# A change to a kernel

A Trainium2 kernel in Tile. Each change is traced through the code before it is run; then its result is given, and at the end why.

## The inputs

From the reference program:

~~~python
D_MODEL = 1024
BATCH = 1
SEQ = 1024
DEPTH = 2
CHUNK = 64
SB_BLOCK = 128
EPS = 1e-6
GLA_HEADS = 4
GLA_HEAD_K = 64
GLA_HEAD_V = 128
GLA_DK = GLA_HEADS * GLA_HEAD_K
GLA_DV = GLA_HEADS * GLA_HEAD_V
GLA_GATE_RANK = 16
GLA_GATE_NORMALIZER = 16.0
SB_HEADS = 8
SB_HEAD_DIM = 64
SB_D = SB_HEADS * SB_HEAD_DIM
MIX_WIDTH = GLA_DV + SB_D
IN_WIDTH = 2 * GLA_DK + 2 * GLA_DV + GLA_GATE_RANK + 3 * SB_D
CONV_WIDTH = 31
D_FF = -(-8 * D_MODEL // (3 * 256)) * 256
N_EVEN = (DEPTH + 1) // 2
N_ODD = DEPTH // 2
kernel_name = "hybrid_gla_stickbreaking_conformer_trunk"
_drawn_inputs = setup_inputs
def setup_inputs(seed: int = 0) -> dict:
    key = jax.random.key(seed)
    ks = iter(jax.random.split(key, 32))
    def nrm(shape, scale):
        return jax.random.normal(next(ks), shape, jnp.float32) * scale
    def gain(shape):
        return 1.0 + nrm(shape, 0.05)
    return {
        "x": nrm((BATCH, SEQ, D_MODEL), 1.0),
        "mix_norm": gain((DEPTH, D_MODEL)),
        "ffn_norm": gain((DEPTH, D_MODEL)),
        "hy_w_in": nrm((N_EVEN, D_MODEL, IN_WIDTH), D_MODEL ** -0.5),
        "hy_w_gate2": nrm((N_EVEN, GLA_GATE_RANK, GLA_DK), GLA_GATE_RANK ** -0.5),
        "hy_b_gate": nrm((N_EVEN, GLA_DK), 0.1),
        "hy_gla_norm": gain((N_EVEN, GLA_HEAD_V)),
        "hy_sb_q_norm": gain((N_EVEN, SB_HEAD_DIM)),
        "hy_sb_k_norm": gain((N_EVEN, SB_HEAD_DIM)),
        "hy_w_out": nrm((N_EVEN, MIX_WIDTH, D_MODEL), MIX_WIDTH ** -0.5),
        "cv_w_pw1": nrm((N_ODD, D_MODEL, 2 * D_MODEL), D_MODEL ** -0.5),
        "cv_b_pw1": nrm((N_ODD, 2 * D_MODEL), 0.02),
        "cv_w_dw": nrm((N_ODD, CONV_WIDTH, D_MODEL), CONV_WIDTH ** -0.5),
        "cv_b_dw": nrm((N_ODD, D_MODEL), 0.02),
        "cv_ln_g": gain((N_ODD, D_MODEL)),
        "cv_ln_b": nrm((N_ODD, D_MODEL), 0.02),
        "cv_w_pw2": nrm((N_ODD, D_MODEL, D_MODEL), D_MODEL ** -0.5),
        "cv_b_pw2": nrm((N_ODD, D_MODEL), 0.02),
        "ffn_w_gate": nrm((DEPTH, D_MODEL, D_FF), D_MODEL ** -0.5),
        "ffn_w_up": nrm((DEPTH, D_MODEL, D_FF), D_MODEL ** -0.5),
        "ffn_w_down": nrm((DEPTH, D_FF, D_MODEL), D_FF ** -0.5),
    }
def setup_inputs(seed=0):
    import zlib
    import numpy as np
    out = dict(_drawn_inputs(seed))
    spreads = {}
    factors = {'hy_b_gate': 2.747,
     'hy_sb_q_norm': 5.062,
     'hy_sb_k_norm': 5.589,
     'cv_b_pw1': 5.86,
     'cv_b_dw': 3.184,
     'cv_ln_b': 6.247,
     'cv_b_pw2': 3.855,
     'hy_gla_norm': 2.747,
     'cv_ln_g': 2.872}
    for name, (base, spread) in spreads.items():
        noise = np.random.default_rng([zlib.crc32(name.encode()), seed]).standard_normal(out[name].shape)
        drawn = base * np.exp(spread * noise) if base else spread * noise
        out[name] = __import__('jax').numpy.asarray(drawn.astype(out[name].dtype))
    for name, factor in factors.items():
        out[name] = (out[name] * factor).astype(out[name].dtype)
    return out
~~~

## The kernel

This version passes the check below. Parts that the changes do not touch are left out, as marked.

~~~python
from contextlib import ExitStack
import concourse.bass as bass
import concourse.tile as tile
from concourse import mybir
from concourse.masks import make_identity
from concourse._compat import with_exitstack
F32 = mybir.dt.float32
F32R = mybir.dt.float32r
I32 = mybir.dt.int32
BF16 = mybir.dt.bfloat16
AF = mybir.ActivationFunctionType
ALU = mybir.AluOpType
DVE = mybir.EngineType.DVE
PSUM = bass.MemoryType.PSUM
DRAM = bass.MemoryType.DRAM
P = 128
D = 1024
T = 1024
NK = D // P
NT = T // P
# ... lines 21 to 27 stand in the diff
LN_EXP_SET = 6
SIGMOID_SET = 2
BACC = dict(dynamic_dma_scratch_size=1024)
def r32(ap):
    return ap.bitcast(F32)
@with_exitstack
def trunk(ctx, tc, x, mix_norm, ffn_norm, hy_w_in, hy_w_gate2, hy_b_gate, hy_gla_norm,
          hy_sb_q_norm, hy_sb_k_norm, hy_w_out, cv_w_pw1, cv_b_pw1, cv_w_dw, cv_b_dw,
          cv_ln_g, cv_ln_b, cv_w_pw2, cv_b_pw2, ffn_w_gate, ffn_w_up, ffn_w_down, out):
# ... lines 37 to 39 left out
    const = ctx.enter_context(tc.tile_pool(name="const", bufs=1))
    hold = ctx.enter_context(tc.tile_pool(name="hold", bufs=1))
    dram = ctx.enter_context(tc.tile_pool(name="dram", bufs=1, space=DRAM))
    ident = const.tile([P, P], F32, name="ident")
    make_identity(nc, ident)
# ... lines 45 to 65 left out
    mixg = [va[:, 8 * l:8 * l + 8] for l in range(2)]
    gq, gk, g_gla, b_gate = va[:, 16:17], va[:, 17:18], va[:, 18:19], va[:, 19:21]
    ffng = [vb[:, 8 * l:8 * l + 8] for l in range(2)]
    b_pw1, b_dw, ln_g, ln_b = vb[:, 16:32], vb[:, 32:40], vb[:, 40:48], vb[:, 48:56]
    def split(hi, lo, src, scale=None, eng=None):
        if scale is None:
            nc.scalar.copy(hi, src)
            (eng or nc.vector).tensor_sub(lo, src, r32(hi))
        else:
            nc.scalar.mul(hi, src, scale)
            nc.vector.scalar_tensor_tensor(lo, src, scale, r32(hi), op0=ALU.mult, op1=ALU.subtract)
    small = ctx.enter_context(tc.tile_pool(name="small", bufs=2))
    weights_es = ctx.enter_context(ExitStack())
    raw_p = weights_es.enter_context(tc.tile_pool(name="raw", bufs=2))
    ws_p = weights_es.enter_context(tc.tile_pool(name="ws", bufs=8))
# ... lines 81 to 88 left out
        for _ in range(3):
# ... lines 90 to 94 left out
    def h_tile(name):
        return hold.tile([P, NK, TH], F32R, name=name, tag="h", bufs=4)
    ACT2, BOTH = [nc.scalar.mul] * 2, [nc.scalar.mul, nc.vector.tensor_scalar_mul]
    def norm_stats(xt, junk, name):
        ss = small.tile([P, 8], F32, name=f"ss_{name}", tag="ss")
        s4 = small.tile([P, 4], F32, name=f"s4_{name}", tag="s4")
        rs = small.tile([P, 4], F32, name=f"rs_{name}", tag="rs")
        for i in range(4):
            for j in range(2):
                nc.scalar.activation(junk[i][j], xt[i][:, 512 * j:512 * j + 512], AF.Square,
                                     accum_out=ss[:, 4 * j + i:4 * j + i + 1])
        nc.vector.tensor_add(s4, ss[:, 0:4], ss[:, 4:8])
        inv_sqrt(rs, s4, 1.0 / D, name)
        return rs
# ... lines 109 to 113 left out
        hi, lo = h_tile(f"hh_{name}"), h_tile(f"hl_{name}")
# ... lines 115 to 120 left out
    def load_cols(w, c0, name, n=256):
        raw = raw_p.tile([P, NK, n], F32, name=f"raw_{name}", tag="raw")
        nc.sync.dma_start(raw, w[:, c0:c0 + n].rearrange("(k p) c -> p k c", p=P))
        return raw
    def load_rows(w, r0, n, j, name):
        raw = raw_p.tile([P, n, 512], F32, name=f"raw_{name}", tag="raw")
        nc.sync.dma_start(raw, w[r0:r0 + P * n, 512 * j:512 * j + 512].rearrange("(k p) c -> p k c", p=P))
        return raw
    def parts(raw_ap, name, shape=(P, NK, P)):
        hi = ws_p.tile(list(shape), F32R, name=f"wh_{name}", tag="ws")
        lo = ws_p.tile(list(shape), F32R, name=f"wl_{name}", tag="ws")
        split(hi, lo, raw_ap, eng=weight_engine[0])
        return hi, lo
    weight_engine = [nc.vector]
    def interleave(main, filler):
        res, done = [], 0
        for i, step in enumerate(main):
            res.append(step)
            n = (len(filler) * (i + 1)) // len(main)
            res += filler[done:n]
            done = n
        return res
    marks = []
    def run(steps):
        ready = [s for s in steps if isinstance(s, tuple)]
        got = {}
        def fetch():
            if ready:
                s = ready.pop(0)
                got[id(s)] = s[0]()
        fetch()
        for s in steps:
            if isinstance(s, tuple):
                w = got.pop(id(s))
                fetch()
                s[1](w)
                marks.append(next(i for i in reversed(nc.cur_bb.bb.instructions) if i.engine == DVE))
            else:
                s()
    def mm3(ps, sh, sl, mh, ml, first, last, **kw):
        nc.tensor.matmul(ps, sh, mh, start=first, stop=False, **kw)
        nc.tensor.matmul(ps, sh, ml, start=False, stop=False, **kw)
        nc.tensor.matmul(ps, sl, mh, start=False, stop=last, **kw)
    def down(w, r0, acts, xt, tiles, ps, tag, j, name):
        n = len(acts)
        def weights():
            raw = load_rows(w, r0, n, j, f"{name}{j}")
            wts = []
            for q in range(0, n, 2):
                m = min(2, n - q)
                hi, lo = parts(raw[:, q:q + m, :], f"{name}{j}{q}", (P, m, 512))
                wts += [(hi[:, e, :], lo[:, e, :]) for e in range(m)]
            return wts
        def body(wts):
            cs = slice(512 * j, 512 * j + 512)
            for i in tiles:
                po = ps.tile([P, 512], F32, name=f"po_{i}_{j}", tag=tag)
                for q in range(n):
                    ah, al = acts[q]()(i)
                    mm3(po, ah, al, *wts[q], q == 0, q == n - 1)
                nc.vector.tensor_add(xt[i][:, cs], xt[i][:, cs], po)
# ... lines 182 to 206 stand in the diff
                            mm3(pm, w[0][:, k, :], w[1][:, k, :], hT()[0][:, k, :], hT()[1][:, k, :],
                                k == 0, k == k0 + 3, skip_group_check=True)
# ... lines 209 to 215 stand in the diff
                prod = pr[1]
            else:
                sigmoid(s, pr[0])
                nc.vector.tensor_mul(s, s, pr[0])
                prod = s
            nc.vector.tensor_mul(prod, s, pr[1])
# ... lines 222 to 237 stand in the diff
                          mybir.DependencyInfo(mybir.DependencyClass.NoSync, mybir.DependencyReason.DATA),
                          reason="activation tables")
    table, users = [], []
    def load_set(set_id):
        ld = nc.scalar.add_instruction(mybir.InstLoadActFuncSet(
            name=nc.get_next_instruction_name(), engine=mybir.EngineType.Activation, act_func_set_id=set_id,
            ins=[], outs=[])).ins
        for i in users + table:
            behind(ld, i)
        users.clear()
        table[:] = [ld]
    def act_in_set(*a, **k):
        i = nc.scalar.activation(*a, **k).ins
        for ld in table:
            behind(i, ld)
        users.append(i)
# ... lines 254 to 256 left out
    dr = lambda name, shape: dram.tile(shape, F32, name=name)
    sr_d = dr("sr_d", [4, P, T])
    gq_d = dr("gq_d", [P, 2, T])
    ke_d = dr("ke_d", [P, 2, T])
    gv_d = dr("gv_d", [T, 512])
    q_d = dr("q_d", [4, P, T])
# ... lines 263 to 269 stand in the diff
            t = x_tile(f"xr{i}")[:, 0:D]
            nc.sync.dma_start(t, xin[i * P:(i + 1) * P, :])
            xres[i] = t
    def out_project(h, ps, ft):
        oT = []
        def load(g):
            if not oT:
                oT.extend((h_tile(f"oTh{h}"), h_tile(f"oTl{h}")))
            for c in range(4 * g, 4 * g + 4):
                o = ft(f"ot{c}{h}")
                nc.sync.dma_start(o, o_d[c, :, TH * h:TH * h + TH])
                split(oT[0][:, c, :], oT[1][:, c, :], o)
        res = []
        for g in (1, 0):
            acts = [lambda c=c: lambda i: (oT[0][:, c, sub(i)], oT[1][:, c, sub(i)]) for c in range(4 * g, 4 * g + 4)]
            res.append(lambda g=g: load(g))
            res += [down(hy_w_out[0], 512 * g, acts, xres, range(4 * h, 4 * h + 4), ps, "b", j, f"wo{g}{h}")
                    for j in range(2)]
        return res
    with ExitStack() as es:
        ftp = es.enter_context(tc.tile_pool(name="ft1", bufs=5))
        tp = es.enter_context(tc.tile_pool(name="t1", bufs=8))
        bcp = es.enter_context(tc.tile_pool(name="bc1", bufs=6))
        wtp = es.enter_context(tc.tile_pool(name="wt1", bufs=2))
        gp = es.enter_context(tc.tile_pool(name="g1", bufs=1))
        psp = es.enter_context(tc.tile_pool(name="ps1", bufs=1, space=PSUM))
        class Ps:
            BUFS = {"a": 2, "b": 2, "zw": 3, "o": 1}
            def tile(self, shape, dt, name, tag):
                return psp.tile(shape, dt, name=name, tag=tag, bufs=self.BUFS[tag])
        ps = Ps()
        psum = lambda tag, name: ps.tile([P, 512], F32, name, tag)
        ft = lambda name: ftp.tile([P, 512], F32, name=name, tag="ft")
# ... lines 303 to 334 left out
        hT = []
# ... lines 336 to 341 left out
            def weights():
                raw = load_cols(w_in, c0, f"{name}{h}")
                return [parts(raw[:, :, P * c:P * c + P], f"{name}{h}{c}") for c in range(2)]
            def body(ws):
                for c, w in enumerate(ws):
                    pm = psum("a", f"pm_{name}_{c}{h}")
                    for k in range(NK):
                        mm3(pm, w[0][:, k, :], w[1][:, k, :], hT[h][0][:, k, :], hT[h][1][:, k, :],
                            k == 0, k == NK - 1)
                    consume(c, pm)
# ... lines 352 to 410 left out
            def weights():
                raw = load_cols(w_in, 512 + 256 * c, f"gv{c}{h}")
                return [parts(raw[:, 4 * kk:4 * kk + 4, :], f"gv{c}{h}{kk}", (P, 4, 256)) for kk in range(2)]
            def body(ws):
                for i in range(4 * h, 4 * h + 4):
                    pm = psum("a", f"pm_gv{c}{i}")[:, 0:256]
                    hh, hl = hT[i // 4]
                    for k in range(NK):
                        wh, wl = ws[k // 4]
                        mm3(pm, hh[:, k, sub(i)], hl[:, k, sub(i)], wh[:, k % 4, :], wl[:, k % 4, :],
                            k == 0, k == NK - 1)
                    vt = ft(f"gv_{c}{i}")[:, 0:256]
                    nc.scalar.copy(vt, pm)
                    nc.sync.dma_start(gv_d[P * i:P * i + P, 256 * c:256 * c + 256], vt)
# ... lines 425 to 596 left out
        def gla_tile(i):
# ... lines 598 to 618 left out
            for n in range(2):
                pu = psum(gt[n], f"pu{i}{n}")
                rw = slice(64 * n, 64 * n + 64)
                for c in range(2):
                    cs = slice(256 * c, 256 * c + 256)
                    ks = slice(P * c, P * c + P)
# ... lines 625 to 632 left out
            on = gp.tile([P, 512], F32, name=f"on{i}", tag="on", bufs=4)
            gla_o[i] = on
            for c in range(2):
                po = psum(gt[2], f"pgo{i}{c}")
# ... lines 637 to 644 left out
        def gla_out(i):
            on = gla_o[i]
            tk = slice(P * i, P * i + P)
            ss = gp.tile([P, 4], F32, name=f"gss{i}", tag="gss", bufs=2)
# ... lines 649 to 652 left out
            rs = gp.tile([P, 4], F32, name=f"grs{i}", tag="grs", bufs=2)
            inv_sqrt(rs, ss, 1.0 / P, f"g{i}")
            nc.vector.tensor_mul(on.rearrange("p (h v) -> p h v", h=4), on.rearrange("p (h v) -> p h v", h=4),
                                 rs.unsqueeze(2).to_broadcast([P, 4, P]))
            sr = t_tile(f"ssr{i}")
            nc.sync.dma_start(sr.rearrange("p (c t) -> p c t", c=4), sr_d[:, :, tk].rearrange("c p t -> p c t"))
            pt = psum("zw", f"pot{i}")
            for hd in range(4):
                nc.tensor.transpose(pt[:, P * hd:P * hd + P], on[:, P * hd:P * hd + P], ident)
            nc.vector.scalar_tensor_tensor(sr, pt, g_gla, sr, op0=ALU.mult, op1=ALU.mult)
# ... lines 663 to 669 left out
        def ffn_in():
            xn = [x_tile(f"xn_f0{i}") for i in range(4)]
            xn = [[t[:, 0:512], t[:, 512:D]] for t in xn]
            hf.extend(norm_half(xres[0:4], xn, norm_stats(xres[0:4], xn, "f00"), ffng[0], ps, ["b"], "f00",
                                BOTH))
        hf = []
        act = lambda name: x_tile(name, F32R)[:, 0:T]
        def first(f):
            def run_first():
                with tc.high_priority(2000):
                    f()
            return run_first
# ... lines 682 to 688 stand in the diff
        lx0, lxa = (lambda: load_x(0)), (lambda: xa.append(load_xa(1)))
        norm1 = lambda: input_norm(1, input_stats(1))
        q, k, v, gv, r = [[[f(p2, h) for h in range(2)] for p2 in range(2)]
                          for f in (sb_q, lambda p2, h: sb_k(p2, h), sb_v, gla_v, gate_r)]
# ... lines 693 to 698 left out
        first_mul = list(last_mul)
        run([q[0][0], lxa, load_columns, k[0][0], norm1, q[1][0], k[1][0], (gate_weights, gla_gate), v[0][0],
             use_sigmoid] + a0[:2] + [v[1][0]] + a0[2:4] + [gkk[0]] + a0[4:6] + [gqq[0]] + a0[6:8] + [gv[0][0]]
            + a0[8:10] + [gv[1][0]] + g0[:1] + a0[10:12] + [r[0][0]] + g0[1:2] + a0[12:14] + [r[1][0]] + g0[2:3]
# ... lines 703 to 722 stand in the diff
        u_pairs = lambda name: [[u_tile(f"{name}{i}{j}")[:, 0:512] for j in range(2)] for i in range(4)]
        def norm(h, gcol, name):
# ... lines 725 to 732 stand in the diff
            nc.sync.dma_start(wr[0:TAPS, :], cv_w_dw[0, :, 512 * hh:512 * hh + 512])
            pw = ps.tile([P, 512], F32, name=f"pwd{hh}", tag="n")
            for k in range(4):
                nc.tensor.transpose(pw[:, 32 * k:32 * k + TAPS], wr[0:TAPS, P * k:P * k + P], ident[0:TAPS, 0:TAPS])
            nc.vector.tensor_copy(wd[:, 4 * hh:4 * hh + 4, 0:TAPS],
                                  pw[:, 0:P].rearrange("p (k j) -> p k j", j=32)[:, :, 0:TAPS])
        halo = cp.tile([P, NK, TAPS - 1], F32, name="halo")
        us = {}
        def pw1_steps(h, hT):
            raws = {}
            def weights(c):
                if c % 2 == 0:
                    for t in range(2):
                        raws[t] = load_cols(cv_w_pw1[0], D * t + P * c, f"p{c}{t}{h}")
                return [parts(raws[t][:, :, P * (c % 2):P * (c % 2) + P], f"p{c}{t}{h}") for t in range(2)]
            def chunk(c, ws):
                u = u_tile(f"u{c}{h}")
# ... lines 750 to 755 left out
                for t, w in enumerate(ws):
                    pm = ps.tile([P, 512], F32, name=f"pp{c}{h}{t}", tag="a")
                    for k in range(NK):
                        mm3(pm, w[0][:, k, :], w[1][:, k, :], hT()[0][:, k, :], hT()[1][:, k, :], k == 0, k == NK - 1)
                    pr.append(pm)
                sg = ft(f"sg{c}{h}")
                nc.scalar.activation(sg, pr[1], AF.Sigmoid, bias=b_pw1[:, NK + c:NK + c + 1])
                nc.vector.scalar_tensor_tensor(u[:, TAPS - 1:], pr[0], b_pw1[:, c:c + 1], sg,
                                               op0=ALU.add, op1=ALU.mult)
                if h == 0:
                    nc.gpsimd.tensor_copy(halo[:, c, :], u[:, TH:TH + TAPS - 1])
            return [(lambda c=c: weights(c), lambda ws, c=c: chunk(c, ws)) for c in range(NK)]
        cT, sums = {}, {}
        def conv_steps(h, chunks, on_pool=()):
            def piece(c, j0, j1):
                u = us[h, c]
                if j0 == 0:
                    cT[h, c] = cvp.tile([P, TH], F32, name=f"cv{h}{c}", tag="cv")
                    sums[h, c] = cT[h, c] if c in on_pool else ps.tile([P, TH], F32, name=f"cs{h}{c}", tag="cv")
                acc = sums[h, c]
                for j in range(j0, j1):
                    tap, w = u[:, j:j + TH], wd[:, c, j:j + 1]
# ... lines 778 to 781 left out
                            m = cvp.tile([P, TH], F32, name=f"tap{h}{c}{j}", tag="tap", bufs=2)
# ... lines 783 to 793 left out
        def layer_norm(h, res):
            xn = {}
            def stats(i):
# ... lines 797 to 800 left out
                mv, rs, nb = lv[:, 0:2], lv[:, 2:3], lv[:, 3:4]
                pl = []
                for j in range(2):
                    pt = ps.tile([P, 512], F32, name=f"plt{h}{i}{j}", tag="n")
                    for k in range(4):
                        nc.tensor.transpose(pt[:, sub(k)], cT[h, 4 * j + k][:, sub(i)], ident)
                    nc.vector.bn_stats(bst[:, j, :], pt)
                    pl.append(pt)
                nc.vector.bn_aggr(mv, bst)
                inv_sqrt(rs, mv[:, 1:2], 1.0, f"l{h}{i}")
                nc.vector.scalar_tensor_tensor(nb, mv[:, 0:1], -1.0, rs, op0=ALU.mult, op1=ALU.mult)
                for j in range(2):
                    nc.scalar.activation(xn[i][j], pl[j], AF.Identity, scale=rs, bias=nb)
            def swish(k):
                if k == 0:
                    res.extend((h_tile(f"sh{h}"), h_tile(f"sl{h}")))
                pt = ps.tile([P, 512], F32, name=f"pls{h}{k}", tag="n")
                for i in range(4):
                    nc.tensor.transpose(pt[:, sub(i)], xn[i][k // 4][:, sub(k)], ident)
                s = ft(f"ls{h}{k}")
                nc.scalar.activation(s, pt, AF.Silu, scale=ln_g[:, k:k + 1], bias=ln_b[:, k:k + 1])
                split(res[0][:, k, :], res[1][:, k, :], s)
            return [lambda i=i: stats(i) for i in range(4)] + [lambda k=k: swish(k) for k in range(NK)]
        def pw2(h, sT):
            res = []
            for g in range(2):
                acts = [lambda k=k: lambda i: (sT[0][:, k, sub(i)], sT[1][:, k, sub(i)])
                        for k in range(4 * g, 4 * g + 4)]
                res += [down(cv_w_pw2[0], 512 * g, acts, xres, range(4 * h, 4 * h + 4), ps, "b", j, f"q{g}{h}")
                        for j in range(2)]
            return res
        def add_bias(h):
            bb = act(f"bb{h}").bitcast(F32)
# ... lines 834 to 1002 stand in the diff
_INS = ['x', 'mix_norm', 'ffn_norm', 'hy_w_in', 'hy_w_gate2', 'hy_b_gate', 'hy_gla_norm', 'hy_sb_q_norm',
        'hy_sb_k_norm', 'hy_w_out', 'cv_w_pw1', 'cv_b_pw1', 'cv_w_dw', 'cv_b_dw', 'cv_ln_g', 'cv_ln_b',
        'cv_w_pw2', 'cv_b_pw2', 'ffn_w_gate', 'ffn_w_up', 'ffn_w_down']
def kernel(**inputs):
# ... lines 1007 to 1011 left out
    for name in _INS:
        a = _np.ascontiguousarray(inputs[name])
        arrays[f"in_{name}_dram"] = a
        args.append(nc.dram_tensor(f"in_{name}_dram", a.shape, mybir.dt.from_np(a.dtype), kind="ExternalInput").ap())
    args.append(nc.dram_tensor("out_0_dram", (1, T, D), F32, kind="ExternalOutput").ap())
# ... lines 1017 to 1020 left out
~~~

## The check

Each version is built for the chip and then run in the instruction-level simulator with its race detector on. The run must end, and the outputs must be finite and agree with the reference within bounds. A version can fail by a data race, a semaphore race, a deadlock, NaN or inf, wrong values, a read of memory that it has not written, or a refusal by the build. The simulator fills memory that was never written with NaN and refuses most reads of bytes that still belong to an earlier tile. Tile gives a tile its slot at its first write; tiles of one tag take their slots in the order in which the code first writes them, while other ready work may be reordered; a deadlock over slots is found when the kernel is built. The race detector takes semaphore waits and drains, with what follows from them, as order. Queue order serves between TensorE's matmuls and transposes, except in the row-tile case below; on another engine it does not order a compute instruction's write after an earlier compute instruction's read, whatever the distance. It also counts as data races, when nothing orders them, two engines on one PSUM bank and 32-partition quadrant, reads included; two matmuls from different row tiles of one tiling mode into one bank and quadrant; and two Pool instructions in which different Q7 cores both read or both write the same 16 partitions, the cores being counted from each operand's start partition. A wait on an engine's compute instruction covers its earlier compute instructions. Most reads of SBUF or PSUM bytes last written under another tensor's name are refused, padding included.

## Change 1, to the kernel above

~~~diff
--- before.py
+++ after.py
@@ -21,7 +21,7 @@
 TH = T // 2
 DFF = 2816
 NF = DFF // P
-NP = NF // 2
+NPS = (7, NF // 2)
 EPS = 1e-6
 TAPS = 31
 MASKED = -1e30
@@ -182,25 +182,27 @@
         return weights, body
     def sub(i):
         return slice(P * (i % 4), P * (i % 4) + P)
-    def ffn_steps(l, h, hT, xt, ps, ft, act, use_silu, group, last=NF, early=None):
+    def ffn_steps(l, h, hT, xt, ps, ft, act, use_silu, groups, keep=None):
         raws, acts = {}, {}
+        order = [f for g in groups for f in g]
         def weights(f):
-            if f % 2 == 0:
-                n = P * min(2, last - f)
-                raws["g"] = load_cols(ffn_w_gate[l], P * f, f"g{l}{f}{h}", n)
-                raws["u"] = load_cols(ffn_w_up[l], P * f, f"u{l}{f}{h}", n)
-            c0 = P * (f % 2)
-            return [parts(raws[t][:, :, c0:c0 + P], f"{t}{l}_{f}_{h}") for t in ("g", "u")]
+            if f not in raws:
+                n = 2 if f + 1 in order else 1
+                pair = {t: load_cols(w[l], P * f, f"{t}{l}{f}{h}", n * P) for t, w in (("g", ffn_w_gate), ("u", ffn_w_up))}
+                for c in range(n):
+                    raws[f + c] = {t: pair[t][:, :, P * c:P * c + P] for t in pair}
+            return [parts(raws[f][t], f"{t}{l}_{f}_{h}") for t in ("g", "u")]
         def chunk(f, ws):
             nm = f"{l}_{f}_{h}"
+            kept = keep is not None and f < NPS[l]
             pr = []
             for t, w in zip(("g", "u"), ws):
                 pr.append(ps.tile([P, 512], F32, name=f"p{t}{nm}", tag="a"))
-                if early is None:
+                if not kept:
                     for k in range(NK):
                         mm3(pr[-1], w[0][:, k, :], w[1][:, k, :], hT()[0][:, k, :], hT()[1][:, k, :],
                             k == 0, k == NK - 1)
-            if early is not None:
+            if kept:
                 for k0 in (0, 4):
                     for t, (pm, w) in enumerate(zip(pr, ws)):
                         for k in range(k0, k0 + 4):
@@ -209,7 +211,7 @@
                         if k0 == 0:
                             m1 = ft(f"m{t}{nm}")
                             nc.scalar.copy(m1, pm)
-                            nc.sync.dma_start(early[t, f], m1)
+                            nc.sync.dma_start(keep[t, f], m1)
             s = ft(f"s{nm}")
             if use_silu:
                 nc.scalar.activation(s, pr[0], AF.Silu)
@@ -222,16 +224,14 @@
             at = act(f"a{nm}")
             split(at[:, 0:TH], at[:, TH:T], prod)
             acts[f] = lambda i: (at[:, sub(i)], at[:, TH + P * (i % 4):TH + P * (i % 4) + P])
-        steps, late, f = [], [], 0
-        while f < last:
-            n = min(group, last - f)
-            for c in range(f, f + n):
+        steps, late = [], []
+        for g in groups:
+            for q, c in enumerate(g):
                 steps.append((lambda c=c: weights(c), lambda ws, c=c: chunk(c, ws)))
-                if c == f + 1:
+                if q == min(1, len(g) - 1):
                     steps += late
-            late = [down(ffn_w_down[l], P * f, [lambda c=c: acts[c] for c in range(f, f + n)], xt,
-                         range(4 * h, 4 * h + 4), ps, "b", j, f"d{l}_{f}_{h}") for j in range(2)]
-            f += n
+            late = [down(ffn_w_down[l], P * g[0], [lambda c=c: acts[c] for c in g], xt,
+                         range(4 * h, 4 * h + 4), ps, "b", j, f"d{l}_{g[0]}_{h}") for j in range(2)]
         return steps + late
     def behind(later, earlier):
         tc.add_manual_dep(later, earlier.name,
@@ -263,7 +263,7 @@
     k_d = dr("k_d", [4, P, T])
     v_d = dr("v_d", [4, P, NT, P])
     o_d = dr("o_d", [8, P, T])
-    m1_d = dr("m1_d", [2, NP, P, TH])
+    m1_d = [dr(f"m1_d{l}", [2, NPS[l], P, TH]) for l in range(2)]
     xres = [None] * NT
     def load_x(h):
         for i in range(4 * h, 4 * h + 4):
@@ -682,7 +682,8 @@
         a0, a1, g0, g1, o0, o1 = [[first(s) for s in f(h)] for f in (sb_steps, gla_steps, gla_out_steps)
                                   for h in range(2)]
         w0 = out_project(0, ps, lambda name: bcp.tile([P, T], F32, name=name, tag="bc")[:, 0:512])
-        f0 = ffn_steps(0, 0, lambda: hf, xres, ps, ft, act, False, 2)
+        f0 = ffn_steps(0, 0, lambda: hf, xres, ps, ft, act, False,
+                       [[0, 1], [2, 3], [4, 5], [6], [14, 15], [16, 17], [18]], m1_d[0])
         input_norm(0, input_stats(0))
         use_ln_exp = lambda: load_set(LN_EXP_SET)
         use_sigmoid = lambda: load_set(SIGMOID_SET)
@@ -703,20 +704,186 @@
             + a0[14:] + [q[0][1]] + g0[3:] + [v[0][1]] + o0[:2] + [q[1][1]] + o0[2:] + [v[1][1], gkk[1], lx0]
             + w0[0:1] + [gqq[1]] + w0[1:3] + [use_ln_exp, k[0][1], k[1][1], use_sigmoid] + w0[3:4] + [gv[0][1]]
             + w0[4:] + [gv[1][1], r[0][1], r[1][1]]
-            + a1[:2] + [ffn_in] + interleave(f0[:-12], interleave(a1[2:], g1 + o1)) + f0[-12:])
+            + a1[:2] + [ffn_in] + interleave(f0[:-4], interleave(a1[2:], g1 + o1)) + f0[-4:])
     cvp = ctx.enter_context(tc.tile_pool(name="cv2", bufs=8))
+    def psum_pools(es, name, banks):
+        pools = {t: es.enter_context(tc.tile_pool(name=f"{name}{t}", bufs=n, space=PSUM)) for t, n in banks}
+        class Ps:
+            def tile(self, shape, dt, name, tag):
+                return pools[tag].tile(shape, dt, name=name, tag=tag)
+        return Ps()
+    def token_sums(l, hi_lo, ps, tags, ft, tiles, t3=None):
+        hi_lo = [hi_lo, (h_tile(f"hh_f{l}1"), h_tile(f"hl_f{l}1"))]
+        b11, b21, b12, b22 = [[[m[:, k, :] for k in ks] for m in hl] for hl in hi_lo for ks in (range(4), range(4, 8))]
+        t2 = [[cvp.tile([P, TH], F32R, name=f"t2_{l}{m}{k}", tag="cv") for k in range(4)] for m in range(2)]
+        xt, gcol = xres[4:8], ffng[l]
+        xn = [[tiles[2 * i + j] for j in range(2)] for i in range(4)]
+        rs = norm_stats(xt, xn, f"f{l}1")
+        for j in range(2):
+            for i in range(4):
+                BOTH[i % 2](xn[i][j], xt[i][:, 512 * j:512 * j + 512], rs[:, i:i + 1])
+        for k in range(4):
+            pt = []
+            for kk in (k, k + 4):
+                pt.append(ps.tile([P, 512], F32, name=f"pt_f{l}1_{kk}", tag=tags[k % 2]))
+                for i in range(4):
+                    nc.tensor.transpose(pt[-1][:, sub(i)], xn[i][kk // 4][:, sub(kk)], ident)
+            g1, g2 = gcol[:, k:k + 1], gcol[:, k + 4:k + 5]
+            r2, r3 = ft(f"r2_{l}{k}"), ft(f"r3_{l}{k}")
+            r1 = cvp.tile([P, TH], F32, name=f"r1_{l}{k}", tag="tap", bufs=2)
+            sub1 = lambda out, in0, g, in1: nc.vector.scalar_tensor_tensor(out, in0, g, in1, op0=ALU.mult, op1=ALU.subtract)
+            nc.scalar.mul(r2, pt[1], g2)
+            nc.scalar.mul(b22[0][k], pt[1], g2)
+            sub1(r3, pt[0], g1, r2)
+            if t3 is not None:
+                split(b12[0][k], b12[1][k], pt[0], g1)
+            sub1(pt[0], pt[0], g1, r32(b11[0][k]))
+            nc.vector.tensor_sub(r1, pt[0], r32(b11[1][k]))
+            sub1(r2, pt[1], g2, r1)
+            split(t2[0][k], t2[1][k], r2, eng=nc.gpsimd)
+            sub1(b22[1][k], pt[1], g2, r32(b22[0][k]))
+            for t, r in ((t3 or b12, r3), (b11, r1)):
+                split(t[0][k], t[1][k], r, eng=nc.gpsimd)
+        return (b11, t2, t3 or b12, b21, b22), hi_lo[1]
+    def five_products(l, blocks, es, order):
+        NP = NPS[l]
+        pools = {}
+        for nm, bufs in order:
+            pools[nm] = es.enter_context(tc.tile_pool(name=f"{nm}3{l}", bufs=bufs))
+        ap3, sp3, fp3, wp3 = [pools[nm] for nm in ("act", "s", "ft", "w")]
+        ps = psum_pools(es, f"ps3{l}", (("b", 2), ("a", 6)))
+        ft = lambda name: fp3.tile([P, 512], F32, name=name, tag="ft")
+        s_tile = lambda name: sp3.tile([P, 512], F32, name=name, tag="s")
+        act = lambda name: ap3.tile([P, T], F32R, name=name, tag="a")
+        k1, k2 = slice(0, 4), slice(4, 8)
+        t1, t2, t3, t4, b22 = blocks
+        before_t4 = marks[-2]
+        def token_sum4(k):
+            r = ft(f"t4_{l}{k}")
+            i = nc.vector.tensor_add(r, r32(t4[0][k]), r32(t4[1][k]))
+            behind(i.ins, before_t4)
+            nc.vector.tensor_sub(r, r, r32(t2[0][k]))
+            nc.vector.tensor_sub(r, r, r32(t2[1][k]))
+            split(t4[0][k], t4[1][k], r, eng=nc.gpsimd)
+        def product(pm, w, b, first=True, alone=False):
+            for k in range(4):
+                mm3(pm, w[0][:, k, :], w[1][:, k, :], b[0][k], b[1][k], first and k == 0, k == 3,
+                    skip_group_check=not alone)
+        def pair_weights(w, t, f):
+            nm = f"{'gu'[t]}{l}{f}"
+            raw = raw_p.tile([P, 2, NK, P], F32, name=f"raw_{nm}", tag="raw")
+            for e in range(2):
+                c0 = P * (NP * e + f)
+                nc.sync.dma_start(raw[:, e], w[:, c0:c0 + P].rearrange("(k p) c -> p k c", p=P))
+            a1, a2 = raw[:, 0], raw[:, 1]
+            u = ft(f"m{nm}")
+            nc.sync.dma_start(u, m1_d[l][t, f])
+            s1 = wp3.tile([P, 4, P], F32, name=f"s1{nm}", tag="w")
+            nc.vector.tensor_add(s1, a2[:, k1, :], a2[:, k2, :])
+            nc.vector.tensor_sub(a2[:, k1, :], a2[:, k1, :], a1[:, k1, :])
+            nc.vector.tensor_sub(a1[:, k1, :], s1, a1[:, k1, :])
+            nc.vector.tensor_sub(a1[:, k2, :], a1[:, k2, :], a1[:, k1, :])
+            s24, s3a = parts(a1, f"s24{nm}"), parts(a2, f"s3a{nm}")
+            ws1 = ws_p.tile([P, NK, P], F32R, name=f"ws1{nm}", tag="ws")
+            split(ws1[:, k1, :], ws1[:, k2, :], s1)
+            part = lambda w, k: (w[0][:, k, :], w[1][:, k, :])
+            return u, part(s24, k1), part(s3a, k1), (ws1[:, k1, :], ws1[:, k2, :]), part(s24, k2), part(s3a, k2)
+        def pair_products(ws, nm, done):
+            u, s2, s3, s1, s4, a22 = ws
+            pm = lambda i: ps.tile([P, 512], F32, name=f"ps{i}{nm}", tag="a")
+            p1, p3, p2 = pm(1), pm(3), pm(2)
+            product(p1, s2, t2, alone=True)
+            product(p3, s1, t1)
+            nc.vector.tensor_add(u, u, p1)
+            v = ft(f"v{nm}")
+            nc.vector.tensor_add(v, u, p3)
+            product(p2, s3, t3)
+            done(1, 1, p2, v)
+            product(p3, s4, b22, first=False)
+            done(0, 1, p3, u)
+            product(p2, a22, t4, first=False)
+            done(1, 0, p2, u)
+        at = {}
+        def pair_steps(f):
+            s = {}
+            def gate(ws):
+                def done(i, j, pm, add):
+                    s[i, j] = s_tile(f"s{f}{i}{j}")
+                    nc.vector.tensor_add(s[i, j], add, pm)
+                    nc.scalar.activation(s[i, j], s[i, j], AF.Silu)
+                pair_products(ws, f"g{l}{f}", done)
+            def up(ws):
+                def done(i, j, pm, add):
+                    c = ft(f"c{f}{i}{j}")
+                    nc.vector.tensor_add(c, add, pm)
+                    nc.vector.tensor_mul(s[i, j], s[i, j], c)
+                    at[NP * i + f, j] = act(f"ap{f}{i}{j}")
+                    split(at[NP * i + f, j][:, 0:TH], at[NP * i + f, j][:, TH:T], s[i, j])
+                pair_products(ws, f"u{l}{f}", done)
+            return [(lambda: pair_weights(ffn_w_gate[l], 0, f), gate), (lambda: pair_weights(ffn_w_up[l], 1, f), up)]
+        down_parts = {}
+        def pair_down(f, js, halves):
+            def weights():
+                if (f, 0) not in down_parts:
+                    raw = raw_p.tile([P, 2, D], F32, name=f"raw_dp{l}{f}", tag="raw")
+                    for e in range(2):
+                        nc.sync.dma_start(raw[:, e, :], ffn_w_down[l][P * (NP * e + f):P * (NP * e + f + 1), :])
+                    down_parts[f, 0] = raw
+                    down_parts[f, 1] = {}
+                raw, got = down_parts[f, 0], down_parts[f, 1]
+                for j in js:
+                    if j not in got:
+                        got[j] = parts(raw[:, :, 512 * j:512 * j + 512], f"dp{l}{f}{j}", (P, 2, 512))
+                return got
+            def body(got):
+                for j in js:
+                    cs = slice(512 * j, 512 * j + 512)
+                    for i in [4 * h + q for h in halves for q in range(4)]:
+                        po = ps.tile([P, 512], F32, name=f"po_{i}_{j}", tag="b")
+                        chunks = (0, 1) if i >= 4 else (1,)
+                        for e in chunks:
+                            a = at[NP * e + f, i // 4]
+                            mm3(po, a[:, sub(i)], a[:, TH + P * (i % 4):TH + P * (i % 4) + P], got[j][0][:, e, :],
+                                got[j][1][:, e, :], e == chunks[0], e == 1)
+                        nc.vector.tensor_add(xres[i][:, cs], xres[i][:, cs], po)
+            return weights, body
+        steps, late = [lambda k=k: token_sum4(k) for k in range(4)], []
+        for f in range(NP):
+            mats = pair_steps(f)
+            steps += mats[:1] + late + mats[1:]
+            if l == 0 and f == NP - 1:
+                late = [pair_down(f, (0, 1), (h,)) for h in range(2)]
+            else:
+                late = [pair_down(f, (j,), (0, 1)) for j in range(2)]
+        return steps, late
+    hT = {}
+    with ExitStack() as mid:
+        weight_engine[0] = nc.vector
+        tp3 = mid.enter_context(tc.tile_pool(name="t3", bufs=1))
+        t3 = tp3.tile([P, 2, 4, TH], F32R, name="t3")
+        with ExitStack() as es:
+            ap = es.enter_context(tc.tile_pool(name="act0", bufs=3))
+            ftp = es.enter_context(tc.tile_pool(name="ft0", bufs=3))
+            xp = es.enter_context(tc.tile_pool(name="xn0", bufs=8))
+            ps = psum_pools(es, "ps0", (("b", 2), ("a", 4), ("n", 2)))
+            ft = lambda name: ftp.tile([P, 512], F32, name=name, tag="ft")
+            act = lambda name: ap.tile([P, T], F32R, name=name, tag="a")
+            f0 = ffn_steps(0, 0, lambda: hf, xres, ps, ft, act, True, [[19, 20, 21]])
+            load_x(1)
+            run(f0[:2] + out_project(1, ps, ft) + f0[2:3])
+            xn = [xp.tile([P, 512], F32, name=f"xn_f01{i}", tag="x") for i in range(8)]
+            blocks, hT["f01"] = token_sums(0, hf, ps, ("n", "a"), ft, xn, [[t3[:, m, k, :] for k in range(4)] for m in range(2)])
+            run(f0[3:])
+        with ExitStack() as es:
+            steps, late = five_products(0, blocks, es, (("act", 4), ("s", 4), ("ft", 6), ("w", 2)))
+            run(steps + late)
     with ExitStack() as es:
         weight_engine[0] = nc.gpsimd
+        up = es.enter_context(tc.tile_pool(name="u2", bufs=11))
         ftp = es.enter_context(tc.tile_pool(name="ft2", bufs=3))
-        ap = es.enter_context(tc.tile_pool(name="act2", bufs=7))
-        up = es.enter_context(tc.tile_pool(name="u2", bufs=10))
+        ap = es.enter_context(tc.tile_pool(name="act2", bufs=6))
         cp = es.enter_context(tc.tile_pool(name="c2", bufs=1))
-        psp2 = es.enter_context(tc.tile_pool(name="ps2", bufs=1, space=PSUM))
-        class Ps2:
-            BUFS = {"a": 3, "b": 2, "n": 2, "cv": 1}
-            def tile(self, shape, dt, name, tag):
-                return psp2.tile(shape, dt, name=name, tag=tag, bufs=self.BUFS[tag])
-        ps = Ps2()
+        ps = psum_pools(es, "ps2", (("b", 2), ("a", 3), ("cv", 1), ("n", 2)))
         ft = lambda name: ftp.tile([P, 512], F32, name=name, tag="ft")
         act = lambda name: ap.tile([P, T], F32R, name=name, tag="a")
         u_tile = lambda name: up.tile([P, TAPS - 1 + TH], F32, name=name, tag="u")
@@ -725,8 +892,6 @@
             xn = u_pairs(f"xn_{name}")
             xt = xres[4 * h:4 * h + 4]
             return norm_half(xt, xn, norm_stats(xt, xn, name), gcol, ps, ["n"], name, ACT2)
-        load_x(1)
-        run(out_project(1, ps, ft))
         wd = cp.tile([P, NK, 32], F32, name="wd")
         for hh in range(2):
             wr = ft(f"wdrow{hh}")
@@ -834,169 +999,30 @@
             nc.sync.dma_start(bb, cv_b_pw2[0].partition_broadcast(P))
             for i in range(4 * h, 4 * h + 4):
                 nc.gpsimd.tensor_add(xres[i], xres[i], bb)
-        hT = {}
         def norm_step(h, gcol, name):
             return lambda: hT.update({name: norm(h, gcol, name)})
         p0 = pw1_steps(0, lambda: hT["c0"])
         p1 = pw1_steps(1, lambda: hT["c1"])
         s0, s1 = [], []
         ln0, ln1 = layer_norm(0, s0), layer_norm(1, s1)
-        f01 = ffn_steps(0, 1, lambda: hT["f01"], xres, ps, ft, act, True, 4)
-        f10 = ffn_steps(1, 0, lambda: hT["f10"], xres, ps, ft, act, True, 4, NP, m1_d)
-        c0 = conv_steps(0, range(NK))
+        f01 = ffn_steps(0, 1, lambda: hT["f01"], xres, ps, ft, act, True, [[14, 15, 16, 17], [18, 19, 20, 21]])
+        f10 = ffn_steps(1, 0, lambda: hT["f10"], xres, ps, ft, act, True,
+                        [[0, 1, 2], [3, 4], [5, 6, 7], [8, 9, 10]], m1_d[1])
+        c0 = interleave(conv_steps(0, (0, 2, 3, 5, 6, 7)), conv_steps(0, (1, 4), (1, 4)))
         c1 = [interleave(conv_steps(1, cs), conv_steps(1, (q,), (q,))) for cs, q in (((0, 2), 1), ((3, 5, 6, 7), 4))]
-        block = lambda hi, lo, ks: ([hi[:, k, :] for k in ks], [lo[:, k, :] for k in ks])
-        blocks, raw_t1 = {}, []
-        def token_sums():
-            hha, hla = hT["f10"]
-            hhb, hlb = h_tile("hh_f11"), h_tile("hl_f11")
-            t2 = [[cvp.tile([P, TH], F32R, name=f"t2_{m}{k}", tag="cv") for k in range(4)] for m in range(2)]
-            for nm, hi, lo in (("1", hha, hla), ("2", hhb, hlb)):
-                blocks["1" + nm], blocks["2" + nm] = [block(hi, lo, ks) for ks in (range(4), range(4, 8))]
-            blocks["t2"] = t2
-            xt, xn, gcol = xres[4:8], u_pairs("xn_f11"), ffng[1]
-            rs = norm_stats(xt, xn, "f11")
-            for j in range(2):
-                for i in range(4):
-                    nc.scalar.mul(xn[i][j], xt[i][:, 512 * j:512 * j + 512], rs[:, i:i + 1])
-            for k in range(4):
-                pt = []
-                for kk in (k, k + 4):
-                    pt.append(ps.tile([P, 512], F32, name=f"pt_f11_{kk}", tag="n"))
-                    for i in range(4):
-                        nc.tensor.transpose(pt[-1][:, sub(i)], xn[i][kk // 4][:, sub(kk)], ident)
-                g1, g2 = gcol[:, k:k + 1], gcol[:, k + 4:k + 5]
-                r2, r3 = ft(f"r2_{k}"), ft(f"r3_{k}")
-                if k < 2:
-                    r1 = cvp.tile([P, TH], F32, name=f"r1_{k}", tag="tap", bufs=2)
-                else:
-                    r1 = u_tile(f"r1_{k}")[:, 0:TH]
-                raw_t1.append(r1)
-                b11, b12, b22 = [[m[k] for m in blocks[b]] for b in ("11", "12", "22")]
-                nc.scalar.mul(r2, pt[1], g2)
-                nc.scalar.mul(b22[0], pt[1], g2)
-                nc.vector.scalar_tensor_tensor(r3, pt[0], g1, r2, op0=ALU.mult, op1=ALU.subtract)
-                nc.vector.scalar_tensor_tensor(pt[0], pt[0], g1, r32(b11[0]), op0=ALU.mult, op1=ALU.subtract)
-                nc.vector.tensor_sub(r1, pt[0], r32(b11[1]))
-                nc.vector.scalar_tensor_tensor(r2, pt[1], g2, r1, op0=ALU.mult, op1=ALU.subtract)
-                split(t2[0][k], t2[1][k], r2, eng=nc.gpsimd)
-                nc.vector.scalar_tensor_tensor(b22[1], pt[1], g2, r32(b22[0]), op0=ALU.mult, op1=ALU.subtract)
-                split(b12[0], b12[1], r3, eng=nc.gpsimd)
-        def token_sum1():
-            for k in range(4):
-                split(blocks["11"][0][k], blocks["11"][1][k], raw_t1[k], eng=nc.gpsimd)
         q0 = pw2(0, s0)
-        run([norm_step(0, mixg[1], "c0"), lambda: add_bias(0)] + p0[:2] + [norm_step(1, ffng[0], "f01")]
-            + interleave(p0[2:] + f01[:25], c0) + interleave(f01[25:31], ln0) + f01[31:]
+        run([norm_step(0, mixg[1], "c0"), lambda: add_bias(0)] + f01[:2] + p0[:2]
+            + interleave(p0[2:] + f01[2:9], c0) + interleave(f01[9:], ln0)
             + [norm_step(1, mixg[1], "c1"), lambda: add_bias(1)] + q0[:2] + p1[:2]
             + interleave(p1[2:4] + q0[2:], c1[0])
-            + [norm_step(0, ffng[1], "f10")] + interleave(p1[4:] + f10[:9], c1[1])
-            + interleave(f10[9:12] + f10[14:15], ln1) + pw2(1, s1) + [token_sums] + f10[12:14] + [token_sum1] + f10[15:])
+            + [norm_step(0, ffng[1], "f10")] + interleave(p1[4:] + f10[:12], c1[1])
+            + interleave(f10[12:14] + f10[16:17], ln1) + pw2(1, s1))
+        xn = [t for pair in u_pairs("xn_f11") for t in pair]
+        blocks, _ = token_sums(1, hT["f10"], ps, ("n", "a"), ft, xn)
+        run(f10[14:16] + f10[17:])
     with ExitStack() as es:
         weight_engine[0] = nc.vector
-        ap3 = es.enter_context(tc.tile_pool(name="act3", bufs=6))
-        sp3 = es.enter_context(tc.tile_pool(name="s3", bufs=4))
-        fp3 = es.enter_context(tc.tile_pool(name="ft3", bufs=6))
-        wp3 = es.enter_context(tc.tile_pool(name="w3", bufs=2))
-        psp3 = es.enter_context(tc.tile_pool(name="ps3", bufs=1, space=PSUM))
-        class Ps3:
-            BUFS = {"a": 6, "b": 2}
-            def tile(self, shape, dt, name, tag):
-                return psp3.tile(shape, dt, name=name, tag=tag, bufs=self.BUFS[tag])
-        ps = Ps3()
-        ft = lambda name: fp3.tile([P, 512], F32, name=name, tag="ft")
-        s_tile = lambda name: sp3.tile([P, 512], F32, name=name, tag="s")
-        act = lambda name: ap3.tile([P, T], F32R, name=name, tag="a")
-        k1, k2 = slice(0, 4), slice(4, 8)
-        t1, t2, t3, t4, b22 = [blocks[b] for b in ("11", "t2", "12", "21", "22")]
-        before_t4 = marks[-2]
-        def token_sum4(k):
-            r = ft(f"t4_{k}")
-            i = nc.vector.tensor_add(r, r32(t4[0][k]), r32(t4[1][k]))
-            behind(i.ins, before_t4)
-            nc.vector.tensor_sub(r, r, r32(t2[0][k]))
-            nc.vector.tensor_sub(r, r, r32(t2[1][k]))
-            split(t4[0][k], t4[1][k], r, eng=nc.gpsimd)
-        def product(pm, w, b, first=True, alone=False):
-            for k in range(4):
-                mm3(pm, w[0][:, k, :], w[1][:, k, :], b[0][k], b[1][k], first and k == 0, k == 3,
-                    skip_group_check=not alone)
-        def pair_weights(w, t, f):
-            nm = f"{'gu'[t]}{f}"
-            raw = raw_p.tile([P, 2, NK, P], F32, name=f"raw_{nm}", tag="raw")
-            for e in range(2):
-                c0 = P * (NP * e + f)
-                nc.sync.dma_start(raw[:, e], w[:, c0:c0 + P].rearrange("(k p) c -> p k c", p=P))
-            a1, a2 = raw[:, 0], raw[:, 1]
-            u = ft(f"m{nm}")
-            nc.sync.dma_start(u, m1_d[t, f])
-            s1 = wp3.tile([P, 4, P], F32, name=f"s1{nm}", tag="w")
-            nc.vector.tensor_add(s1, a2[:, k1, :], a2[:, k2, :])
-            nc.vector.tensor_sub(a2[:, k1, :], a2[:, k1, :], a1[:, k1, :])
-            nc.vector.tensor_sub(a1[:, k1, :], s1, a1[:, k1, :])
-            nc.vector.tensor_sub(a1[:, k2, :], a1[:, k2, :], a1[:, k1, :])
-            s24, s3a = parts(a1, f"s24{nm}"), parts(a2, f"s3a{nm}")
-            ws1 = ws_p.tile([P, NK, P], F32R, name=f"ws1{nm}", tag="ws")
-            split(ws1[:, k1, :], ws1[:, k2, :], s1)
-            part = lambda w, k: (w[0][:, k, :], w[1][:, k, :])
-            return u, part(s24, k1), part(s3a, k1), (ws1[:, k1, :], ws1[:, k2, :]), part(s24, k2), part(s3a, k2)
-        def pair_products(ws, nm, done):
-            u, s2, s3, s1, s4, a22 = ws
-            pm = lambda i: ps.tile([P, 512], F32, name=f"ps{i}{nm}", tag="a")
-            p1, p3, p2 = pm(1), pm(3), pm(2)
-            product(p1, s2, t2, alone=True)
-            product(p3, s1, t1)
-            nc.vector.tensor_add(u, u, p1)
-            v = ft(f"v{nm}")
-            nc.vector.tensor_add(v, u, p3)
-            product(p2, s3, t3)
-            done(1, 1, p2, v)
-            product(p3, s4, b22, first=False)
-            done(0, 1, p3, u)
-            product(p2, a22, t4, first=False)
-            done(1, 0, p2, u)
-        at = {}
-        def pair_steps(l, f):
-            s = {}
-            def gate(ws):
-                def done(i, j, pm, add):
-                    s[i, j] = s_tile(f"s{f}{i}{j}")
-                    nc.vector.tensor_add(s[i, j], add, pm)
-                    nc.scalar.activation(s[i, j], s[i, j], AF.Silu)
-                pair_products(ws, f"g{f}", done)
-            def up(ws):
-                def done(i, j, pm, add):
-                    c = ft(f"c{f}{i}{j}")
-                    nc.vector.tensor_add(c, add, pm)
-                    nc.vector.tensor_mul(s[i, j], s[i, j], c)
-                    at[NP * i + f, j] = act(f"ap{f}{i}{j}")
-                    split(at[NP * i + f, j][:, 0:TH], at[NP * i + f, j][:, TH:T], s[i, j])
-                pair_products(ws, f"u{f}", done)
-            return [(lambda: pair_weights(ffn_w_gate[l], 0, f), gate), (lambda: pair_weights(ffn_w_up[l], 1, f), up)]
-        raw_d = {}
-        def pair_down(l, f, j):
-            def weights():
-                if j == 0:
-                    raw_d[f] = raw_p.tile([P, 2, D], F32, name=f"raw_dp{f}", tag="raw")
-                    for e in range(2):
-                        nc.sync.dma_start(raw_d[f][:, e, :], ffn_w_down[l][P * (NP * e + f):P * (NP * e + f + 1), :])
-                return parts(raw_d[f][:, :, 512 * j:512 * j + 512], f"dp{f}{j}", (P, 2, 512))
-            def body(ws):
-                cs = slice(512 * j, 512 * j + 512)
-                for i in range(NT):
-                    po = ps.tile([P, 512], F32, name=f"po_{i}_{j}", tag="b")
-                    chunks = (0, 1) if i >= 4 else (1,)
-                    for e in chunks:
-                        a = at[NP * e + f, i // 4]
-                        mm3(po, a[:, sub(i)], a[:, TH + P * (i % 4):TH + P * (i % 4) + P], ws[0][:, e, :], ws[1][:, e, :],
-                            e == chunks[0], e == 1)
-                    nc.vector.tensor_add(xres[i][:, cs], xres[i][:, cs], po)
-            return weights, body
-        steps, late = [lambda k=k: token_sum4(k) for k in range(4)], []
-        for f in range(NP):
-            mats = pair_steps(1, f)
-            steps += mats[:1] + late + mats[1:]
-            late = [pair_down(1, f, j) for j in range(2)]
+        steps, late = five_products(1, blocks, es, (("act", 6), ("s", 4), ("ft", 10), ("w", 2)))
         store = lambda j: [nc.sync.dma_start(xout[i * P:(i + 1) * P, 512 * j:512 * j + 512],
                                              xres[i][:, 512 * j:512 * j + 512]) for i in range(NT)]
         run(steps + [late[0], lambda: store(0), late[1], lambda: store(1)])
~~~

### Trace

1. Hunks in order.
   - `NP` becomes `NPS = (7, 11)`.
   - `ffn_steps` takes explicit `groups`, loads weight columns in pairs by `f not in raws` (tag "raw"), writes `keep[t, f]`, and places `late` after `q == min(1, len(g) - 1)`.
   - `m1_d` becomes two DRAM tiles.
   - `f0` in the first phase gets groups 0..6 and 14..18, and its tail slice becomes `[:-4]`.
   - New shared code: `psum_pools`, `token_sums` (tags "cv", "tap", "h", "ft") and `five_products` (its own "act", "s", "ft", "w" pools and 8 banks).
   - A new `mid` phase runs chunks 19..21, the output projection and the layer 0 products.
   - Phase 2 has `u2` 11 and `act2` 6, with new group lists for `f01` and `f10`. Phase 3 calls `five_products(1, ...)`.

2. Coverage of layer 0.
   - Half 0 has chunks 0..6 direct, 14..18 direct, and 19..21 in `mid`. Chunks 7..13 come from `done(1, 0, ...)`.
   - Half 1 has 0..13 from `done(0, 1)` and `done(1, 1)`, and 14..21 from `f01`. All 22 chunks appear once per half.
   - For layer 1, `f10` covers 0..10 and the products cover the rest.

3. `keep`. For `f0`, `f < NPS[0]` gives f = 0..6 against shape `[2, 7, P, TH]`. For `f10`, f = 0..10 goes against 11. The reader `m1_d[l][t, f]` runs f in `range(NP)`, so every row read has been written.

4. PSUM banks. The sums are 2+4+2 = 8 in `ps0`, 2+6 = 8 in `ps3{l}`, and 2+3+1+2 = 8 in `ps2`. Each `[P, 512]` fp32 tile is one 2 KiB bank, so the eight banks suffice.

5. SBUF of the scoped phases, per partition, with u tiles padded to 2176 bytes.
   - Old phase 2: ft 6144 + act 28672 + u 21760 + c2 1984 = 58560.
   - New phase 2: 6144 + 24576 + 23936 + 1984 = 56640.
   - `mid`, first part: t3 16384 + 12288 + 6144 + 16384 = 51200. Second part: 16384 + 16384 + 8192 + 12288 + 4096 = 57344.
   - Phase 3: 24576 + 8192 + 20480 + 4096 = 57344.
   - None exceeds the 58560 that already fitted above the same `cv2` and outer pools.

6. Overwrites in `token_sums`. For layer 0, `b11` is `hf` rows 0..3, rewritten by the split of `r1`. Its last chunk readers, 19..21, are in `run(f0[:2] + ... + f0[2:3])`, which is traced earlier; `f0[3:]` holds only the downs, which read `acts`. `r1` uses tag "tap" with 2 slots, and each is freed by the split in its own k iteration. With `t3` given, `b12` keeps the normal activations, so `hT["f01"]` is whole for `f01`.

7. Operand legality. The Pool splits read `r1`, `r2`, `r3`, which are SBUF tiles. The subtractions that read `pt` run on VectorE with one PSUM tensor input each. The Trainium skill's PSUM page allows at most one such input and no Pool access to PSUM; both hold here.

8. Raw slots in `ffn_steps`: can a pair of chunks be split by another raw load? `raw_p` has `bufs=2`, and one pair load takes both slots (g and u). They stay held until `parts(raws[f + 1][t], ...)` of the second chunk has read them.
   - `f0` groups: pairs (0,1), (2,3), (4,5), single 6, (14,15), (16,17), single 18. `late` follows the second chunk or the single, so no pair straddles.
   - `f0` in `mid`: (19,20), then the projection, then 21 alone. No straddle.
   - `f01`: (14,15), (16,17), (18,19) then `late`, (20,21). No straddle.

9. `f10` with `[[0, 1, 2], [3, 4], [5, 6, 7], [8, 9, 10]]`, all in one `order`.
   - f=0 loads (0,1). f=2 finds 3 in `order` and loads (2,3). f=4 finds 5 in `order`, so n=2, and loads (4,5).
   - Group `[3, 4]` reaches q=1 at chunk 4, and `steps += late` then inserts the two downs of `[0, 1, 2]`.
   - The list is c0 c1 c2 c3 c4 d0j0 d0j1 c5 c6 d3j0 d3j1 c7 c8 c9 d5j0 d5j1 c10 d8j0 d8j1. `f10[:12]` ends at c7, so it contains c4, d0j0, d0j1, c5 in that order.
   - `fetch` pops tuples in list order, one ahead. The weight code is therefore traced as c4, d0j0, d0j1, c5; prefetching does not bring c5 forward.

10. The slots at that point. c4's weights write raw g(4,5) and u(4,5), filling both slots. d0j0's `load_rows` then allocates a third "raw" tile, whose DMA is its first write and needs one of those slots. Each slot is released only after all its readers, and the last reader is `parts(raws[5][t], ...)` in c5's weights.

11. Can c5's splits run before d0j0's load? Their outputs are tiles of tag "ws". In code order, d0j0's four ws tiles (n=3: two for q=0, two for q=2) and d0j1's four are first written before c5's four. Tiles of one tag get their first writes in code order, so c5's ws tiles wait for d0j0's. Those are written by `split` from d0j0's raw, which has not been loaded. The cycle is: d0j0 raw → release of g(4,5) or u(4,5) → c5 ws → d0j0 ws → d0j0 raw. Engine timing does not enter it.

12. Does the earlier form share this? There the load was on `f % 2 == 0` and groups of 4 put `late` after `c == f + 1`, the odd member, so each pair was finished before a down loaded. The new three-chunk group shifts the parity. The pair (6,7) straddles d3j0 and d3j1 in the same way.

13. Remaining loads. `pw1_steps` pairs are listed as `p1[:2]`, `p1[2:4]`, `p1[4:]` and `p0[:2]`, `p0[2:]`, all even cuts, with only conv fillers (no weight loads) between members. In `five_products`, a gate or up raw takes one slot and is consumed by its own weights, and each down raw is shared by two adjacent steps. These close.

14. Act slots. Tag "a" in phase 2 holds at most acts 5..10, which is 6 of 6, before d5 frees three, so that tag does not block first.

15. Forecast: the arithmetic, shapes, banks and space hold on the printed lines. The slot cycle over "raw" and "ws" at chunk 4 of `f10` is certain on every schedule and should be found while the kernel is built, before any value is computed. The expected failure is a deadlock.

Verdict before the run: it deadlocks (chance of passing: 7 in 100).

### Result

The version deadlocked.

~~~text
DeadlockException: Deadlock detected!
Tile raw_d1_0_00_14090 (needed by I-14091, InstDMACopy from kernel.py::127) is waiting for a slot of tag 'raw' of pool 'raw' (bufs=2); all of that tag's slots are held by raw_g140_13985, raw_u140_13987.
Tile plt110_14786 (needed by I-14787, InstMatmult from kernel.py::971) is waiting for a slot of tag 'n' of pool 'ps2n' (bufs=2); all of that tag's slots are held by plt100_14753, plt101_14759.
If the tiles on a line above must be live at the same time, raise bufs= for their tag or give some of them another tag.
  line 1043, in kernel: with tile.TileContext(nc, schedule_with_timeline_sim=True) as tc:
~~~

## Trying a fix

Steps 9 to 12 found it: `raw_g140_13985` and `raw_u140_13987`, the pair (4,5), hold both `raw` slots that `raw_d1_0_00_14090` needs. The `plt110_14786` line is likely a consequence. Pairing only inside a group cures this and the straddling pair (6,7), keeping the grouping.

~~~diff
--- before.py
+++ after.py
@@ -185,8 +185,7 @@
     def ffn_steps(l, h, hT, xt, ps, ft, act, use_silu, groups, keep=None):
         raws, acts = {}, {}
-        order = [f for g in groups for f in g]
         def weights(f):
             if f not in raws:
-                n = 2 if f + 1 in order else 1
+                n = 2 if any(f in g and f + 1 in g for g in groups) else 1
                 pair = {t: load_cols(w[l], P * f, f"{t}{l}{f}{h}", n * P) for t, w in (("g", ffn_w_gate), ("u", ffn_w_up))}
                 for c in range(n):
~~~

`f10` now loads (0,1), 2, (3,4), (5,6), 7, (8,9), 10, so its downs, run after 4, 6 and 10, find both raw slots releasable. The other group lists keep their pairs. No tile grows, and acts 5 to 10 still fit six slots. The main risk is the `plt110_14786` wait, whose neighbouring lines are partly left out, or a fault in later code that the deadlock hid. Chance of passing: 80 in 100.

The patched version passed the check.

The run confirms that pairing inside a group closes the deadlock, and that `plt110_14786` hid no second fault; the patched version was not run on a chip. The patch cures the fault and keeps the whole regrouping. It replaces the pairs (2,3), (4,5) and (6,7) by (3,4) and (5,6), which costs one load more: seven loads per matrix in `f10` instead of six. The straddle of (6,7) goes with the same line, though no run tested it alone.

## Why change 1 failed

The slot rules come from the check's text: a slot is given at a tile's first write, and the first writes of one tag follow code order. A "raw" slot is free again only after the last reader of its tile, so a down that loads between the two members of a pair closes a cycle. Its "ws" link is likely, since the message names no "ws" tile.

Before the change, pairs began at even chunks and every group of four began at one. `if c == f + 1: steps += late` therefore always followed the second member of a pair.

On a chip. The build stops while the instructions are being ordered, so no program exists and nothing reaches a chip.

The trace in hindsight. The forecast was right, and steps 9 to 11 decided it: they predicted the two holders and the waiter that the message names.

Steps 9 to 11 hold on a recount: `f10[:12]` ends at chunk 7. The phase sums of step 5, 58560, 56640, 51200 and 57344, add up.

Step 5's "c2 1984" and step 13's "only conv fillers" rest partly on left-out lines. The patched version keeps the lines that steps 2 to 7 argue from and passed. The straddle of (6,7) named in step 12 is not reported separately; the patched version lacks it, since it loads (5,6) and then 7.

To carry over. When a change regroups chunks whose weights are loaded in pairs into a two-slot tag, list the loads and `parts` calls in traced order and check that no other load of that tag falls between the two members of a pair.
